# Earlier, reordered prefetch of the second expert's w1 pieces, per-tile write-back of the PLE projection, and a new heavy/light interleave for the expert order

A Trainium2 kernel in raw Bass, reviewed for correctness before it was run.

## The reference

~~~python
import math
import jax
import jax.numpy as jnp
from jax import lax
import numpy as np
D_MODEL = 1024
BATCH = 1
SEQ = 512
DEPTH = 1
CHUNK = 64
PLE_DIM = 256
SB_HEADS = 8
SB_HEAD_DIM = 64
SB_WIDTH = SB_HEADS * SB_HEAD_DIM
SGU_GROUPS = 8
SGU_WIDTH = 512
SGU_GROUP_DIM = SGU_WIDTH // SGU_GROUPS
SGU_BLOCK = 128
QBLK = 128
N_EXPERTS = 32
TOP_K = 4
D_EXPERT = 1024
SWIGLU_ALPHA = 1.702
SWIGLU_LIMIT = 7.0
MOE_BLOCK = 128
EPS = 1e-6
SPLITS = (SB_WIDTH, SB_WIDTH, SB_WIDTH, SGU_WIDTH, SGU_WIDTH, D_MODEL, D_MODEL)
IN_COLS = sum(SPLITS)
kernel_name = 'hybrid_stickbreak_sgu_moe_block'
def rmsnorm(x, g):
    xf = x.astype(jnp.float32)
    y = xf * lax.rsqrt(jnp.mean(xf * xf, axis=-1, keepdims=True) + EPS)
    return (y * g.astype(jnp.float32)).astype(x.dtype)
def layernorm(x, g):
    xf = x.astype(jnp.float32)
    mu = jnp.mean(xf, axis=-1, keepdims=True)
    var = jnp.mean(jnp.square(xf - mu), axis=-1, keepdims=True)
    return ((xf - mu) * lax.rsqrt(var + EPS) * g.astype(jnp.float32)).astype(x.dtype)
def stick_breaking_attention(q, k, v):
    S = q.shape[2]
    scale = 1.0 / math.sqrt(q.shape[-1])
    outs = []
    for qb in range(S // QBLK):
        L = (qb + 1) * QBLK
        qi = q[:, :, qb * QBLK:L]
        z = jnp.einsum('bhtd,bhsd->bhts', qi, k[:, :, :L]).astype(jnp.float32) * scale
        t_pos = qb * QBLK + jnp.arange(QBLK)
        s_pos = jnp.arange(L)
        mask = s_pos[None, :] < t_pos[:, None]
        log_1mb = jnp.where(mask, jax.nn.log_sigmoid(-z), 0.0)
        rest = lax.cumsum(log_1mb, axis=3, reverse=True) - log_1mb
        w = jnp.where(mask, jnp.exp(jax.nn.log_sigmoid(z) + rest), 0.0)
        outs.append(jnp.einsum('bhts,bhsd->bhtd', w.astype(v.dtype), v[:, :, :L]))
    return jnp.concatenate(outs, axis=2)
def spatial_gating(u, vs, norm_g, w_s, b_s):
    B, S, _ = u.shape
    u = jax.nn.gelu(u)
    vs = layernorm(jax.nn.gelu(vs), norm_g)
    pos = jnp.arange(SGU_BLOCK)
    cmask = (pos[None, :] // CHUNK) <= (pos[:, None] // CHUNK)
    w_m = jnp.where(cmask[None], w_s, 0.0).astype(vs.dtype)
    vg = vs.reshape(B, S // SGU_BLOCK, SGU_BLOCK, SGU_GROUPS, SGU_GROUP_DIM)
    sv = jnp.einsum('gts,bnsgc->bntgc', w_m, vg) + b_s.T[None, None, :, :, None]
    return u * sv.reshape(B, S, SGU_WIDTH)
def token_mixer(a, w_in, w_out_a, w_out_b, w_out, sgu_norm, sgu_w, sgu_b):
    B, S, _ = a.shape
    zz = a @ w_in
    idx = list(np.cumsum(SPLITS)[:-1])
    q, k, v, u, vs, ga, gb = jnp.split(zz, idx, axis=-1)
    heads = lambda t: t.reshape(B, S, SB_HEADS, SB_HEAD_DIM).transpose(0, 2, 1, 3)
    o_a = stick_breaking_attention(heads(q), heads(k), heads(v))
    o_a = o_a.transpose(0, 2, 1, 3).reshape(B, S, SB_WIDTH)
    o_b = spatial_gating(u, vs, sgu_norm, sgu_w, sgu_b)
    merged = jax.nn.sigmoid(ga) * (o_a @ w_out_a) + jax.nn.sigmoid(gb) * (o_b @ w_out_b)
    return merged @ w_out
def moe(c, w_router, b_router, w1, b1, w2, b2):
    B, S, D = c.shape
    T = B * S
    cf = c.reshape(T, D)
    logits = (cf @ w_router + b_router).astype(jnp.float32)
    top_vals, top_idx = lax.top_k(logits, TOP_K)
    gates = jax.nn.softmax(top_vals, axis=-1).astype(c.dtype)
    e_flat = top_idx.reshape(-1)
    g_flat = gates.reshape(-1)
    tok_flat = jnp.repeat(jnp.arange(T), TOP_K)
    order = jnp.argsort(e_flat)
    e_sorted = e_flat[order]
    counts = jnp.bincount(e_flat, length=N_EXPERTS)
    offsets = jnp.cumsum(counts) - counts
    padded = ((counts + MOE_BLOCK - 1) // MOE_BLOCK) * MOE_BLOCK
    pad_end = jnp.cumsum(padded)
    pad_off = pad_end - padded
    rank = jnp.arange(T * TOP_K) - offsets[e_sorted]
    dest = pad_off[e_sorted] + rank
    n_blocks = -(-(T * TOP_K + N_EXPERTS * (MOE_BLOCK - 1)) // MOE_BLOCK)
    n_slots = n_blocks * MOE_BLOCK
    slot_tok = jnp.zeros((n_slots,), jnp.int32).at[dest].set(tok_flat[order].astype(jnp.int32))
    slot_gate = jnp.zeros((n_slots,), c.dtype).at[dest].set(g_flat[order])
    starts = jnp.arange(n_blocks) * MOE_BLOCK
    block_e = jnp.minimum(jnp.sum(starts[:, None] >= pad_end[None, :], axis=1), N_EXPERTS - 1)
    xs = cf[slot_tok].reshape(n_blocks, MOE_BLOCK, D)
    def expert_block(args):
        xb, e = args
        hh = xb @ w1[e] + b1[e]
        x_glu = jnp.minimum(hh[:, ::2], SWIGLU_LIMIT)
        x_lin = jnp.clip(hh[:, 1::2], -SWIGLU_LIMIT, SWIGLU_LIMIT)
        act = x_glu * jax.nn.sigmoid(SWIGLU_ALPHA * x_glu) * (x_lin + 1.0)
        return act @ w2[e] + b2[e]
    ys = lax.map(expert_block, (xs, block_e)).reshape(n_slots, D)
    out = jnp.zeros((T, D), c.dtype).at[slot_tok].add(ys * slot_gate[:, None])
    return out.reshape(B, S, D)
def setup_inputs(seed: int = 0) -> dict:
    key = jax.random.key(seed)
    ks = jax.random.split(key, 24)
    f32 = jnp.float32
    nrm = lambda k, shape, s: jax.random.normal(k, shape, f32) * s
    gain = lambda k, shape: 1.0 + 0.02 * jax.random.normal(k, shape, f32)
    return {
        'x': jax.random.normal(ks[0], (BATCH, SEQ, D_MODEL), f32),
        'p': jax.random.normal(ks[1], (DEPTH, BATCH, SEQ, PLE_DIM), f32),
        'g_mix': gain(ks[2], (DEPTH, D_MODEL)),
        'w_in': nrm(ks[3], (DEPTH, D_MODEL, IN_COLS), D_MODEL ** -0.5),
        'w_out_a': nrm(ks[4], (DEPTH, SB_WIDTH, D_MODEL), SB_WIDTH ** -0.5),
        'w_out_b': nrm(ks[5], (DEPTH, SGU_WIDTH, D_MODEL), SGU_WIDTH ** -0.5),
        'w_out': nrm(ks[6], (DEPTH, D_MODEL, D_MODEL), D_MODEL ** -0.5),
        'sgu_norm': gain(ks[7], (DEPTH, SGU_WIDTH)),
        'sgu_w': nrm(ks[8], (DEPTH, SGU_GROUPS, SGU_BLOCK, SGU_BLOCK), SGU_BLOCK ** -0.5),
        'sgu_b': 1.0 + 0.02 * jax.random.normal(ks[9], (DEPTH, SGU_GROUPS, SGU_BLOCK), f32),
        'g_moe': gain(ks[10], (DEPTH, D_MODEL)),
        'w_router': nrm(ks[11], (DEPTH, D_MODEL, N_EXPERTS), D_MODEL ** -0.5),
        'b_router': nrm(ks[12], (DEPTH, N_EXPERTS), 0.01),
        'w1': nrm(ks[13], (DEPTH, N_EXPERTS, D_MODEL, 2 * D_EXPERT), D_MODEL ** -0.5),
        'b1': nrm(ks[14], (DEPTH, N_EXPERTS, 2 * D_EXPERT), 0.02),
        'w2': nrm(ks[15], (DEPTH, N_EXPERTS, D_EXPERT, D_MODEL), D_EXPERT ** -0.5),
        'b2': nrm(ks[16], (DEPTH, N_EXPERTS, D_MODEL), 0.02),
        'g_ple': gain(ks[17], (DEPTH, D_MODEL)),
        'w_ple_gate': nrm(ks[18], (DEPTH, D_MODEL, D_MODEL), D_MODEL ** -0.5),
        'w_ple_proj': nrm(ks[19], (DEPTH, PLE_DIM, D_MODEL), PLE_DIM ** -0.5),
        'g_final': gain(ks[20], (D_MODEL,)),
    }
def reference(x, p, g_mix, w_in, w_out_a, w_out_b, w_out, sgu_norm, sgu_w, sgu_b,
              g_moe, w_router, b_router, w1, b1, w2, b2, g_ple, w_ple_gate, w_ple_proj, g_final):
    h = x
    for i in range(DEPTH):
        a = rmsnorm(h, g_mix[i])
        h = h + token_mixer(a, w_in[i], w_out_a[i], w_out_b[i], w_out[i],
                            sgu_norm[i], sgu_w[i], sgu_b[i])
        c = rmsnorm(h, g_moe[i])
        h = h + moe(c, w_router[i], b_router[i], w1[i], b1[i], w2[i], b2[i])
        pg = jax.nn.sigmoid(rmsnorm(h, g_ple[i]) @ w_ple_gate[i])
        h = h + pg * (p[i] @ w_ple_proj[i])
    return rmsnorm(h, g_final)
_drawn_inputs = setup_inputs
def setup_inputs(seed=0):
    import zlib
    import numpy as np
    out = dict(_drawn_inputs(seed))
    spreads = {}
    factors = {'b1': 6.145, 'b2': 7.048, 'g_ple': 45.33, 'g_final': 8.691}
    for name, (base, spread) in spreads.items():
        noise = np.random.default_rng([zlib.crc32(name.encode()), seed]).standard_normal(out[name].shape)
        drawn = base * np.exp(spread * noise) if base else spread * noise
        out[name] = jnp.asarray(drawn.astype(out[name].dtype))
    for name, factor in factors.items():
        out[name] = (out[name] * factor).astype(out[name].dtype)
    return out
~~~

## The kernel before

This version passed the check below.

Parts that the change does not touch are left out, as marked.

~~~python
from contextlib import ExitStack
import concourse.bass as bass
from concourse import mybir
ALU = mybir.AluOpType
ACT = mybir.ActivationFunctionType
F32 = mybir.dt.float32
BF16 = mybir.dt.bfloat16
I32 = mybir.dt.int32
U32 = mybir.dt.uint32
AX_X = mybir.AxisListType.X
P = 128
EPS = 1e-6
SWIGLU_ALPHA = 1.702
SWIGLU_LIMIT = 7.0
TOP_K = 4
SLOTS = 64
SGU_CHUNK = 64
def hybrid_block(nc, x, p, g_mix, w_in, w_out_a, w_out_b, w_out, sgu_norm, sgu_w, sgu_b, g_moe, w_router,
                 b_router, w1, b1, w2, b2, g_ple, w_ple_gate, w_ple_proj, g_final, out, dbg=None):
    T, D = x.shape[1], x.shape[2]
    NT = T // P
    KD = D // P
    WIDTH = w_out_a.shape[1]
    KW = WIDTH // P
    HD = 64
    HP = WIDTH // (2 * HD)
    GROUPS = sgu_w.shape[1]
    E = w_router.shape[2]
    DE = w2.shape[2]
    PLE = p.shape[3]
    KP = PLE // P
    MAX_BLOCKS = (E * (SLOTS - 1) + T * TOP_K) // SLOTS
    NG = MAX_BLOCKS + 1
    ROWS = T + SLOTS
    CH = KD * WIDTH
    assert CH == 4096 and D == 1024 and DE == 1024 and NT == 4 and E == 32
    with ExitStack() as ctx:
        def sb(name, shape, dt=F32):
            return ctx.enter_context(nc.sbuf_tensor(name, shape, dt))
        def sem(name):
            return ctx.enter_context(nc.semaphore(name))
        c_rows = nc.dram_tensor("c_rows", (T, D), F32).ap()
        acc_rows = nc.dram_tensor("acc_rows", (ROWS, D), F32).ap()
        pp_rows = nc.dram_tensor("pp_rows", (T, D), F32).ap()
        pp_rows_v = pp_rows.rearrange("(t p) n -> p t n", p=P)
        acc_halves = acc_rows.rearrange("r (h n) -> (r h) n", h=2)
        arena = sb("arena", [P, 11 * CH])
# ... lines 48 to 82 left out
        g_mix_c = sb("g_mix_c", [P, KD])
        g_ple_c = sb("g_ple_c", [P, KD])
        sgu_g_c = sb("sgu_g_c", [P, KW])
        sgu_b_bc = out_work[:, 0:512].rearrange("p (g t) -> p g t", g=GROUPS // 2)
        b_router_bc = sb("b_router_bc", [P, E])
        w_router_sb = sb("w_router_sb", [P, KD, E])
        small = sb("small", [P, 64])
        bn6 = sb("bn6", [P, NT, 6])
        bn2 = sb("bn2", [P, NT, 2])
        iota_i = sb("iota_i", [P, NG], I32)
        iota_f = sb("iota_f", [P, NG])
        tok1_f = sb("tok1_f", [P, NT])
        pad_c = sb("pad_c", [P, 2])
        pad_i = sb("pad_i", [P, 6], I32)
        tok_idx = sb("tok_idx", [P, NG], I32)
        dst_idx = sb("dst_idx", [P, NG], I32)
        gate_tab = sb("gate_tab", [P, NG])
        cum_i = sb("cum_i", [P, E + 1], I32)
        side_i = sb("side_i", [P, E + 1], I32)
        perm_i = sb("perm_i", [P, E + 1], I32)
        g_idx = sb("g_idx", [SLOTS, 1], I32)
        s_idx = sb("s_idx", [P, 1], I32)
        g_moe_bc = xg
        place_terms = out_work[:, 0:3 * E + 1]
        place_col = out_work[:, 128:130]
        ATT = (NT + 3 + 2 + 1) * P
        att_e = [chunk(9, 0, ATT), chunk(9, ATT, ATT)]
        att_s = [chunk(9, 2 * ATT, ATT), act_work[:, 0:ATT]]
        sp_sum = [[chunk(9, 3 * ATT, 2 * P), out_work[:, 512:512 + P]],
                  [act_work[:, ATT:ATT + 2 * P], out_work[:, 512 + P:512 + 2 * P]]]
        cT = out_work[:, :].rearrange("p (k t) -> p k t", k=KD)
        route = chunk(9).rearrange("p (j n) -> p j n", j=NT * TOP_K)
        lg = sb("lg", [P, NT, E])
        top_v = sb("top_v", [P, NT, 8])
        top_i = sb("top_i", [P, NT, 8], U32)
        top_f = sb("top_f", [P, NT, 8])
        onehot = xT[:, :, :].rearrange("p k s -> p (k s)").rearrange("p (t k e) -> p t k e", t=NT, k=TOP_K)
        mask = sb("mask", [P, NT, E])
        mask_b = sb("mask_b", [P, NT, E], BF16)
        gates = sb("gates", [P, NT, TOP_K])
        gsum = sb("gsum", [P, NT])
        grec = sb("grec", [P, NT])
        nmax = sb("nmax", [P, NT])
        n_blk = sb("n_blk", [P, 2, E])
        cum_f = sb("cum_f", [P, E + 1])
        heavy = sb("heavy", [P, 6, E])
        n_heavy = sb("n_heavy", [P, 8])
        zeros_e = sb("zeros_e", [P, E])
        posm = sb("posm", [P, NT, E])
        pos = sb("pos", [P, NT * TOP_K])
        pos_i = sb("pos_i", [P, 3, NT * TOP_K], I32)
        pos_f = lg[:, 0, 0:2 * NT * TOP_K].rearrange("p (a j) -> p a j", a=2)
        load_i = pos_i[:, :, :].rearrange("p a j -> p (a j)")[:, 0:E]
        tab_t = mask[:, :, :].rearrange("p (a t) e -> p a (t e)", a=2)
        ps = ctx.enter_context(nc.psum_tensor("ps", [P, 8, 512], F32))
        place_sums = ps[:, 1, 0:3 * E + 1]
        s = {n: sem(n) for n in (
            "g_mix_in", "small_in", "g_bc_in", "wm_in", "bias_in", "x_again", "const_dve", "const_pool", "ident_ok",
            "sq_done", "rms_ok", "sqrt_done", "xn_ok", "xT_tr", "aT_act", "aT_dve", "wm_tr", "wmT_ok",
            "unit_done", "evac_act", "evac_dve", "z_done", "tri_done",
            "abs_ok", "ln_ok", "exp_ok", "sp_ok", "sp_masked", "w_ok", "w_masked",
            "ln_stats", "ln_std", "vs_ok", "ob_ok", "ob_tmp", "merged_ok", "oa_ok",
            "h_ok", "h_sq", "h_var", "h_std", "c_ok", "c_tr", "cT_ok", "logit_done", "c_written", "acc_done",
            "top_ok", "gexp_ok", "mask_ok", "rank_done", "route_ok", "place_ok", "place_done", "table_done", "first_ok", "tables_ok",
            "dve_step", "act_step", "pool_step", "bias_ok",
            "tx_done", "xg_in", "xT_ok", "hA_done", "hB_done", "glu_ok", "sig_ok", "act_ok",
            "tA_done", "actT_ok", "mm2lo_done", "y_done", "y_ok", "y_free", "sel_ok", "moe_step", "tx_turn", "dma_turn", "load_turn",
            "p_in", "p_tr", "pT_ok", "pp_done", "pp_ok", "pp_written", "pp_in", "t_sq", "t_var", "t_std", "t_rec",
            "h_tr", "hT_act", "hT_dve",
            "pg_done", "pg_sig", "h2_ok", "f_sq", "f_var", "f_std", "out_ok", "out_written",
        )}
        w1_in = [sem(f"w1_in_{j}") for j in range(4)]
        w2lo_in = [sem(f"w2lo_in_{j}") for j in range(2)]
        w2hi_in = [sem(f"w2hi_in_{j}") for j in range(2)]
        x_in = [sem(f"x_in_{t}") for t in range(NT)]
        ring_in = {c: sem(f"ring_in_{c}") for c in (2, 3, 6, 7)}
        GROUP_BUF = {"q": 2, "k": 3, "v": 6, "vs": 7, "u": 2, "ga0": 3, "ga1": 6, "gb0": 7, "gb1": 2,
                     "woa": 3, "wob": 2, "wo0": 7, "wo1": 6}
        LOAD_ORDER = ["q", "k", "v", "vs", "u", "ga0", "ga1", "gb0", "gb1", "woa", "wo1", "wo0", "wob"]
        COLS = {"q": 0, "k": 1, "v": 2, "u": 3, "vs": 4, "ga0": 5, "ga1": 6, "gb0": 7, "gb1": 8}
        fill = [(g, j) for g in ("vs", "u", "ga0", "ga1", "gb0", "gb1") for j in range(4)]
        units = [(g, j) for g in ("q", "k", "v") for j in range(4)]
        pe_plan = [("unit", u) for u in units]
        PER = len(fill) // HP // 2
        for hp in range(HP):
            pe_plan.append(("z", hp))
            pe_plan += [("unit", u) for u in fill[2 * PER * hp:2 * PER * hp + PER]]
            pe_plan.append(("tri", hp))
            pe_plan += [("unit", u) for u in fill[2 * PER * hp + PER:2 * PER * (hp + 1)]]
            pe_plan.append(("unit", ("out", hp)))
            if hp == 2:
                pe_plan += [("unit", ("sv", j)) for j in range(GROUPS // 2)]
            if hp == 0:
# ... lines 176 to 178 left out
        MIX_UNITS = len(units)
        units += [("wo", j) for j in range(2 * NT)]
        ON_ACT = ("q", "v", "vs", "u", "ga0", "ga1", "gb0", "gb1", "out")
# ... lines 182 to 205 left out
        OFF = {0: 0, 1: 512, 3: 896, 2: 1024}
# ... lines 207 to 215 left out
        pT = chunk(10, 3072, 1024).rearrange("p (k t) -> p k t", k=KP)
        pp_out = chunk(7).rearrange("p (t n) -> p t n", t=NT)
        wg = w1_buf[:, 0, 0]
        pp = chunk(8).rearrange("p (t n) -> p t n", t=NT)
# ... lines 220 to 228 left out
        def _(sp):
# ... lines 230 to 248 left out
                sp.dma_start(sgu_g_c[:], sgu_norm[0].rearrange("(k p) -> p k", p=P)).then_inc(s["small_in"], 16)
                sp.dma_start(g_ple_c[:], g_ple[0].rearrange("(k p) -> p k", p=P)).then_inc(s["small_in"], 16)
            for j in range(GROUPS):
                sp.dma_start(sgu_b_bc[64 * (j % 2):64 * (j % 2) + 64, j // 2, :],
                             sgu_b[0, j:j + 1, :].to_broadcast([64, P])).then_inc(s["small_in"], 16)
            sp.dma_start(b_router_bc[:], b_router[0:1, :].to_broadcast([P, E])).then_inc(s["small_in"], 16)
            sp.dma_start(w_router_sb[:], w_router[0].rearrange("(k p) e -> p k e", p=P)).then_inc(s["small_in"], 16)
            sp.dma_start(wm_raw, sgu_w[0].rearrange("g t s -> t g s")).then_inc(s["wm_in"], 16)
            for g in LOAD_ORDER[1:4]:
                load_group(g)
            sp.dma_start(g_moe_bc[:], g_moe[0:1, :].to_broadcast([P, D])).then_inc(s["g_bc_in"], 16)
            for i in range(3):
                sp.dma_start(bias_f32[32 * i:32 * i + 32, 0:2 * DE], b1[0]).then_inc(s["bias_in"], 16)
                sp.dma_start(bias_f32[32 * i:32 * i + 32, 2 * DE:3 * DE], b2[0]).then_inc(s["bias_in"], 16)
            for g in LOAD_ORDER[4:-1]:
                load_group(g)
            sp.wait_ge(s["unit_done"], unit_no[("out", HP - 1)])
            for t in range(NT):
                sp.dma_start(xs[:, t, :], x_v[:, t, :]).then_inc(s["x_again"], 16)
            load_group(LOAD_ORDER[-1])
            sp.wait_ge(s["ob_ok"], GROUPS // 2)
            sp.dma_start(wproj, w_ple_proj[0].rearrange("(k p) n -> p k n", p=P)).then_inc(s["p_in"], 16)
            sp.dma_start(p_sb, p[0, 0].rearrange("(t p) d -> p t d", p=P)).then_inc(s["p_in"], 16)
            def arrival(j, n):
                if j < 8:
                    return w1_in[j % 4], 16 * (2 * n + j // 4 + 1)
                return (w2lo_in if j < 10 else w2hi_in)[j % 2], 16 * (n + 1)
            def load_piece(j, e, side):
                k = slice(2 * (j % 4), 2 * (j % 4) + 2)
                if j < 8:
                    dst = w1_buf[:, side, j // 4, k, :]
                    src = w1_v[:, e, k, DE * (j // 4):DE * (j // 4 + 1)]
                else:
                    h2 = slice(2 * (j % 2), 2 * (j % 2) + 2)
                    dst = w2lo_buf[:, side, h2, :] if j < 10 else w2hi_buf[:, h2, :]
                    src = w2_v[:, e, 2 * (j - 8):2 * (j - 8) + 2, :]
                sp.dma_start(dst, src).then_inc(arrival(j, 0)[0], 16)
            def load_first(js, e):
                for i, j in enumerate(js):
                    if i >= 3:
                        sp.wait_ge(*arrival(js[i - 3], e))
                    load_piece(j, e, e)
            sp.wait_ge(s["merged_ok"], KD)
            sp.wait_ge(s["unit_done"], unit_no[("wob", KD - 1)])
            load_first(range(10), 0)
            sp.wait_ge(s["unit_done"], len(units))
            sp.wait_ge(s["acc_done"], 16 * (NT + 1))
            sp.wait_ge(s["c_ok"], NT)
            load_first(range(6), 1)
            for half in range(2):
                sp.wait_ge(s["pp_ok"], 2 * half + 2)
                if half:
                    sp.wait_ge(s["xg_in"], 16)
                sp.dma_start(pp_rows_v[:, 2 * half:2 * half + 2, :],
                             pp_out[:, 2 * half:2 * half + 2, :]).then_inc(s["pp_written"], 16)
            sp.wait_ge(s["pp_written"], 32)
            sp.wait_ge(s["tables_ok"], 1)
            load_first(range(6, 10), 1)
            first_expert = sp.value_load(perm_i[0:1, 0:1], min_val=0, max_val=1)
            for j in (10, 11):
                load_piece(j, first_expert, None)
            with sp.Fori(2, E) as pos_:
                two_back = sp.value_load(cum_i[0:1, bass.ds(pos_ - 1, 1)], min_val=1, max_val=MAX_BLOCKS)
                last_expert = sp.value_load(perm_i[0:1, bass.ds(pos_ - 1, 1)], min_val=0, max_val=E - 1)
                expert = sp.value_load(perm_i[0:1, bass.ds(pos_, 1)], min_val=0, max_val=E - 1)
                side = sp.value_load(side_i[0:1, bass.ds(pos_, 1)], min_val=0, max_val=1)
                AT = 4
                order = [(j, pos_) for j in range(AT)] + [(j, pos_ - 1) for j in (10, 11)] + \
                    [(j, pos_) for j in range(AT, 10)]
                seq = [(j, p_ - 1) for j, p_ in order[-3:]] + order
                for i, (j, p_) in enumerate(order):
                    if j == 0:
                        sp.wait_ge(s["hA_done"], two_back)
                    elif j == 4:
                        sp.wait_ge(s["hB_done"], two_back)
                    elif j == 8:
                        sp.wait_ge(s["mm2lo_done"], two_back)
                    elif j == 10:
                        sp.wait_ge(s["y_done"], two_back)
                    sp.wait_ge(*arrival(*seq[i]))
                    sp.sem_inc(s["load_turn"], 1)
                    load_piece(j, expert if j < 10 else last_expert, side)
            last_expert = sp.value_load(perm_i[0:1, E - 1:E], min_val=0, max_val=E - 1)
            one_back = sp.value_load(cum_i[0:1, E - 1:E], min_val=1, max_val=MAX_BLOCKS)
            sp.wait_ge(s["y_done"], one_back)
            sp.sem_inc(s["load_turn"], 1)
            for j in (10, 11):
                load_piece(j, last_expert, None)
            nb = sp.value_load(cum_i[0:1, E:E + 1], min_val=1, max_val=MAX_BLOCKS)
            wg_v = w_ple_gate[0].rearrange("(k p) n -> p k n", p=P)
            sp.wait_ge(s["hA_done"], nb)
            sp.dma_start(wg[:, :, 0:512], wg_v[:, :, 0:512]).then_inc(wg_in[0], 16)
            sp.wait_ge(s["acc_done"], 16 * (NT + 1) + nb * 16)
            for t in range(NT):
                sp.dma_start(hf[:, t, :], acc_rows[t * P:(t + 1) * P, :]).then_inc(acc_in[t], 16)
                if t == 1:
                    sp.dma_start(wg[:, :, 512:], wg_v[:, :, 512:]).then_inc(wg_in[1], 16)
            sp.dma_start(gf_bc, g_final.rearrange("(a d) -> a d", a=1).to_broadcast([P, D])).then_inc(s["pp_in"], 16)
            sp.dma_start(pp, pp_rows_v).then_inc(s["pp_in"], 16)
            for t in range(NT):
                for n in range(2):
                    sl = slice(512 * n, 512 * n + 512)
# ... lines 351 to 354 left out
        def _(pe):
# ... lines 356 to 509 left out
            def projection(t, n):
                if n == 0 and t > 1:
                    pe.wait_ge(s["pp_ok"], t - 1)
                for k in range(KP):
                    last = pe.matmul(ps[:, 4 + 2 * (t % 2) + n, :], pT[:, k, t * P:(t + 1) * P],
# ... lines 515 to 543 left out
            def act_transposes(g, b):
# ... lines 545 to 547 left out
                last.then_inc(s["tA_done"], 1)
            pe.wait_ge(s["xg_in"], 16)
            x_transposes()
            def experts_block(g, e, n_load, side):
                pe.wait_ge(s["sel_ok"], e + 1)
                pe.wait_ge(s["xT_ok"], g + 1)
                for b in range(2):
                    for half in range(2):
                        col = DE * b + 512 * half
                        pe.matmul(ps[64 * half:64 * half + 64, b, :], sel_cur[:, side, :], bias_sb[:, col:col + 512],
                                  start=True, stop=False, skip_group_check=True)
                    for k in range(KD):
                        if b == 1 and k == 4:
                            act_transposes(g, 0)
                        if k % 2 == 0:
                            pe.wait_ge(w1_in[k // 2], 32 * n_load + 16 * (b + 1))
                        for half in range(2):
                            last = pe.matmul(ps[64 * half:64 * half + 64, b, :], xT[:, k, :],
                                             w1_buf[:, side, b, k, 512 * half:512 * half + 512],
                                             start=False, stop=(k == KD - 1), skip_group_check=True)
                    last.then_inc(s["hA_done" if b == 0 else "hB_done"], 1)
                pe.wait_ge(s["xg_in"], 16 * g + 32)
                pe.sem_inc(s["tx_turn"], 1)
                x_transposes()
                pe.wait_ge(s["y_ok"], g + 1)
                for half in range(2):
                    col = 2 * DE + 512 * half
                    pe.matmul(ps[64 * half:64 * half + 64, 2, :], sel_cur[:, side, :],
                              bias_sb[:, col:col + 512], start=True, stop=False, skip_group_check=True)
                for b in range(2):
                    pe.wait_ge(s["actT_ok"], 2 * g + b + 1)
                    w2 = (w2lo_buf[:, side], w2hi_buf)[b]
                    for k in range(4):
                        if b == 0 and k == 2:
                            act_transposes(g, 1)
                        if k % 2 == 0:
                            if b == 0:
                                pe.wait_ge(w2lo_in[k // 2], 16 * n_load + 16)
                            else:
                                pe.wait_ge(w2hi_in[k // 2], 16 * e + 16)
                        for half in range(2):
                            last = pe.matmul(ps[64 * half:64 * half + 64, 2, :],
                                             actT[:, b, k % 2, 64 * (k // 2):64 * (k // 2) + 64],
                                             w2[:, k, 512 * half:512 * half + 512],
                                             start=False, stop=(b == 1 and k == 3), skip_group_check=True)
                    last.then_inc(s["mm2lo_done" if b == 0 else "y_done"], 1)
# ... lines 594 to 631 left out
        def _(act):
# ... lines 633 to 711 left out
            for t in range(NT):
                act.wait_ge(s["pp_done"], t + 1)
                act.activation(pp_out[:, t, :], ps[:, 4 + 2 * (t % 2):6 + 2 * (t % 2), :].rearrange("p b n -> p (b n)"),
                               ACT.Copy).then_inc(s["pp_ok"], 1)
            def x_copy():
                act.activation(xT[:, :, :].rearrange("p k s -> p (k s)"), ps[:, 3, :], ACT.Copy).then_inc(s["xT_ok"], 1)
# ... lines 718 to 763 left out
        def _(dve):
# ... lines 765 to 770 left out
            for t in range(NT):
# ... lines 772 to 775 left out
                link(dve.reciprocal(small[:, 16 + t:17 + t], small[:, 4 + t:5 + t]))
                dve.tensor_scalar(xs[:, t, :], xs[:, t, :], small[:, 16 + t:17 + t], None,
                                  ALU.mult).then_inc(s["xn_ok"], 1)
            dve.wait_ge(s["g_mix_in"], 16)
            dve.wait_ge(s["xT_tr"], 1)
            for k in range(1, KD, 2):
                dve.tensor_scalar(aT[:, k, :], ps[:, k, :], g_mix_c[:, k:k + 1], None, ALU.mult).then_inc(s["aT_dve"], 1)
            dve.wait_ge(s["small_in"], 16 * (4 + GROUPS))
            dve.wait_ge(s["wm_tr"], 1)
# ... lines 785 to 810 left out
            def sigmoid(u):
# ... lines 812 to 814 left out
                gt = (gateA if g[1] == "a" else gateB)[:, 4 * int(g[2]) + j, :]
                link(dve.tensor_scalar(gt, gt, 1.0, None, ALU.add))
                link(dve.reciprocal(gt, gt))
            for kind, a in pe_plan:
# ... lines 819 to 822 left out
                elif kind == "unit" and a == ("vs", 3):
                    dve.wait_ge(s["evac_act"], evac_of[a][1])
                    for t in range(NT):
                        link(dve.bn_stats(bn6[:, t, :], vs[:, t, :]))
                        link(dve.bn_aggr(bn2[:, t, :], bn6[:, t, :]))
                    dve.tensor_scalar(small[:, 8:12], bn2[:, :, 1], EPS, None, ALU.add).then_inc(s["ln_stats"], 1)
                elif kind == "ln":
                    dve.wait_ge(s["ln_std"], 1)
                    link(dve.reciprocal(small[:, 56:60], small[:, 12:16]))
                    for t in range(NT):
                        dve.tensor_scalar(vs[:, t, :], vs[:, t, :], bn2[:, t, 0:1], small[:, 56 + t:57 + t],
                                          ALU.subtract, ALU.mult).then_inc(s["vs_ok"], 1)
                elif kind == "z":
                    zs = [ps[:, 3 * i:3 * i + 3, :].rearrange("p b n -> p (b n)")[:, 0:ATT] for i in range(2)]
                    for i in range(2):
                        dve.wait_ge(s["ln_ok"], 2 * a + i + 1)
                        dve.scalar_tensor_tensor(out=att_s[i], in0=zs[i], scalar=0.0, in1=att_e[i],
                                                 op0=ALU.max, op1=ALU.add).then_inc(s["sp_ok"], 1)
            dve.wait_ge(s["x_again"], 16 * NT)
            dve.wait_ge(s["g_bc_in"], 16)
# ... lines 843 to 851 left out
                dve.tensor_scalar(small[:, 24 + t:25 + t], small[:, 20 + t:21 + t], 1.0 / D, EPS, ALU.mult,
                                  ALU.add).then_inc(s["h_var"], 1)
                dve.wait_ge(s["h_std"], t + 1)
                link(dve.reciprocal(small[:, 60 + t % 2:61 + t % 2], small[:, 28 + t:29 + t]))
                dve.scalar_tensor_tensor(out=xs[:, t, :], in0=h[:, t, :], scalar=small[:, 60 + t % 2:61 + t % 2],
                                         in1=g_moe_bc[:, :], op0=ALU.mult, op1=ALU.mult).then_inc(s["c_ok"], 1)
            dve.wait_ge(s["const_pool"], 1)
            link(dve.tensor_copy(iota_f[:, :], iota_i[:, :]))
            for ts in (range(NT - 1), range(NT - 1, NT)):
                sl = slice(ts[0], ts[-1] + 1)
                dve.wait_ge(s["logit_done"], ts[-1] + 1)
                for t in ts:
                    last = dve.tensor_tensor(lg[:, t, :], logit_ps(t), b_router_bc[:, :], ALU.add)
                link(last)
                for t in ts:
                    last = dve.max(top_v[:, t, :], lg[:, t, :])
                link(last)
                dve.tensor_scalar(nmax[:, sl], top_v[:, sl, 0], -1.0, None, ALU.mult).then_inc(s["top_ok"], 1)
                for t in ts:
                    last = dve.max_index(top_i[:, t, :], top_v[:, t, :], lg[:, t, :])
                link(last)
                link(dve.tensor_copy(top_f[:, sl, :], top_i[:, sl, :]))
                for t in ts:
                    last = dve.tensor_tensor(onehot[:, t, :, :],
                                             top_f[:, t, 0:TOP_K].unsqueeze(2).to_broadcast([P, TOP_K, E]),
                                             iota_f[:, 0:E].unsqueeze(1).to_broadcast([P, TOP_K, E]), ALU.is_equal)
                link(last)
                for t in ts:
                    last = dve.tensor_reduce(mask[:, t, :], onehot[:, t, :, :].rearrange("p k e -> p e k"), AX_X,
                                             ALU.add)
                link(last)
                dve.tensor_copy(mask_b[:, sl, :], mask[:, sl, :]).then_inc(s["mask_ok"], 1)
            dve.wait_ge(s["gexp_ok"], 1)
            link(dve.reciprocal(grec[:, :], gsum[:, :]))
            link(dve.tensor_tensor(gates[:, :, :], gates[:, :, :], grec[:, :].unsqueeze(2).to_broadcast([P, NT, TOP_K]),
                                   ALU.mult))
            place, nb = mask[:, 0, :], mask[:, 1, :]
            dve.wait_ge(s["rank_done"], 1)
            cnt = ps[:, 2, NT * E:(NT + 1) * E]
            link(dve.tensor_scalar(n_blk[:, 1, :], cnt, float(SLOTS), 1.0, ALU.is_gt, ALU.add))
            for j in range(2, T // SLOTS):
                link(dve.scalar_tensor_tensor(out=nb if j == T // SLOTS - 1 else n_blk[:, j % 2, :], in0=cnt,
                                              scalar=float(SLOTS * j), in1=n_blk[:, (j - 1) % 2, :],
                                              op0=ALU.is_gt, op1=ALU.add))
            N2 = E - 2
            hv, cnt_h, hi_n, lo_n, t0, t1 = (heavy[:, i, 2:E] for i in range(6))
            n_h, n_l, n_m, x_h, x_h1 = (n_heavy[:, i:i + 1] for i in range(5))
            link(dve.tensor_scalar(hv, nb[:, 2:E], 1.0, None, ALU.is_gt))
            link(dve.tensor_tensor_scan(cnt_h, zeros_e[:, 2:E], hv, 0.0, ALU.add, ALU.add))
            dve.tensor_copy(n_h, heavy[:, 1, E - 1:E])
            link(dve.tensor_scalar(n_l, heavy[:, 1, E - 1:E], -1.0, float(N2), ALU.mult, ALU.add))
            link(dve.tensor_tensor(n_m, n_h, n_l, ALU.min))
            link(dve.tensor_tensor(x_h, n_h, n_m, ALU.subtract))
            dve.tensor_scalar(x_h1, x_h, -1.0, None, ALU.add)
            dve.tensor_tensor(hi_n, cnt_h, hv, ALU.subtract)
            dve.tensor_tensor(place[:, 0:1], nb[:, 1:2], nb[:, 0:1], ALU.is_lt)
            link(dve.tensor_tensor(place[:, 1:2], nb[:, 1:2], nb[:, 0:1], ALU.is_ge))
            link(dve.tensor_tensor(lo_n, iota_f[:, 0:N2], hi_n, ALU.subtract))
            dve.tensor_scalar(t0, hi_n, x_h1, 0.0, ALU.subtract, ALU.max)
            link(dve.tensor_scalar(t1, lo_n, n_m, None, ALU.min))
            dve.tensor_tensor(t0, t0, hi_n, ALU.add)
            link(dve.scalar_tensor_tensor(out=t1, in0=t1, scalar=x_h, in1=lo_n, op0=ALU.add, op1=ALU.add))
            link(dve.tensor_tensor(t0, t0, t1, ALU.subtract))
            link(dve.tensor_tensor(t0, t0, hv, ALU.mult))
            link(dve.scalar_tensor_tensor(out=place[:, 2:E], in0=t0, scalar=2.0, in1=t1, op0=ALU.add, op1=ALU.add))
            link(dve.tensor_tensor(mask[:, 2:4, :], mask[:, 0:2, :], ident[:, 0:E].unsqueeze(1).to_broadcast([P, 2, E]),
                                   ALU.mult))
            link(dve.tensor_reduce(place_col, mask[:, 2:4, :], AX_X, ALU.add))
            p_place, p_blocks = place_col[:, 0:1], place_col[:, 1:2]
            dve.tensor_scalar(place_terms[:, 0:E], place, p_place, p_blocks, ALU.is_gt, ALU.mult)
            dve.tensor_scalar(place_terms[:, E:2 * E + 1], iota_f[:, 0:E + 1], p_place, p_blocks, ALU.is_gt, ALU.mult)
            link(dve.tensor_scalar(place_terms[:, 2 * E + 1:3 * E + 1], iota_f[:, 0:E], p_place, tok1_f[:, 0:1],
                                   ALU.is_equal, ALU.mult))
            dve.sem_inc(s["place_ok"], 1)
            dve.wait_ge(s["place_done"], 1)
            link(dve.tensor_scalar(mask[:, 2, :], place_sums[:, 0:E], -float(SLOTS), None, ALU.mult))
            link(dve.tensor_tensor(posm[:, :, :], ps[:, 2, 0:NT * E].rearrange("p (t e) -> p t e", t=NT),
                                   mask[:, 2, :].unsqueeze(1).to_broadcast([P, NT, E]), ALU.add))
            dve.wait_ge(s["c_written"], 16 * NT)
            for t in range(NT):
                last = dve.tensor_tensor(onehot[:, t, :, :], onehot[:, t, :, :],
                                         posm[:, t, :].unsqueeze(1).to_broadcast([P, TOP_K, E]), ALU.mult)
            link(last)
            link(dve.tensor_reduce(pos[:, :], onehot[:, :, :, :].rearrange("p t k e -> p (t k) e"), AX_X, ALU.add))
            link(dve.tensor_copy(pos_i[:, 0, :], pos[:, :]))
            link(dve.tensor_scalar(pos_i[:, 1, :], pos_i[:, 0, :], 6, None, ALU.arith_shift_right))
            link(dve.tensor_scalar(pos_i[:, 2, :], pos_i[:, 0, :], SLOTS - 1, None, ALU.bitwise_and))
            link(dve.tensor_copy(pos_f[:, :, :], pos_i[:, 1:3, :]))
            for t in range(NT):
                ks = slice(TOP_K * t, TOP_K * t + TOP_K)
                shape = [P, TOP_K, NG]
                io = iota_f[:, :].unsqueeze(1).to_broadcast(shape)
                hot = route[:, ks, P:P + NG]
                for d in range(2):
                    dve.tensor_tensor(route[:, ks, SLOTS * d:SLOTS * d + SLOTS], io,
                                      pos_f[:, 1, ks].unsqueeze(2).to_broadcast(shape), ALU.is_equal)
                link(dve.tensor_tensor(hot, io, pos_f[:, 0, ks].unsqueeze(2).to_broadcast(shape), ALU.is_equal))
                link(dve.tensor_tensor(route[:, ks, P + NG:P + 2 * NG], hot,
                                       gates[:, t, :].unsqueeze(2).to_broadcast(shape), ALU.mult))
                dve.tensor_scalar(hot, hot, tok1_f[:, t:t + 1], None, ALU.mult).then_inc(s["route_ok"], 1)
            dve.tensor_scalar(cum_i[:, :], place_sums[:, E:2 * E + 1], -1.0, None, ALU.mult)
            link(dve.tensor_scalar(cum_f[:, 0:E], place_sums[:, 2 * E + 1:3 * E + 1], -1.0, -1.0, ALU.mult, ALU.add))
            link(dve.tensor_scalar(side_i[:, :], iota_f[:, 0:E + 1], cum_f[:, 0:1], None, ALU.add))
            link(dve.tensor_scalar(side_i[:, :], side_i[:, :], 1, None, ALU.bitwise_and))
            dve.tensor_copy(load_i[:, 2:E], iota_i[:, 2:E])
            dve.tensor_copy(load_i[:, 0:2], cum_f[:, 0:2])
            dve.memset(perm_i[:, E:E + 1], 0)
            dve.tensor_copy(perm_i[:, 0:E], cum_f[:, 0:E])
            dve.wait_ge(s["table_done"], 1)
            tab = ps[:, 0, 0:NG]
            dve.tensor_scalar(g_idx[:, :], ps[0:SLOTS, 0, 0:1], -1.0, 0.0, ALU.add, ALU.max).then_inc(s["first_ok"], 1)
            dve.tensor_scalar(tok_idx[:, :], tab, -1.0, 0.0, ALU.add, ALU.max)
            dve.tensor_copy(gate_tab[:, :], ps[:, 0, NG:2 * NG])
            dve.tensor_scalar(tab_t[:, 0, :], tab, 0.0, pad_c[:, 0:1], ALU.is_equal, ALU.mult)
# ... lines 966 to 969 left out
            STEPS = 10
            def experts_block(g):
                for b in range(2):
                    hh = ps[:, b, :].rearrange("p (n two) -> p n two", two=2)
                    dve.wait_ge(s["hA_done" if b == 0 else "hB_done"], g + 1)
                    dve.tensor_scalar(glu[:, b, :], hh[:, :, 0], SWIGLU_LIMIT, None, ALU.min).then_inc(s["glu_ok"], 1)
                    dve.tensor_scalar(lin[:, b, :], hh[:, :, 1], SWIGLU_LIMIT, -SWIGLU_LIMIT, ALU.min,
                                      ALU.max).then_inc(s["moe_step"], 1)
                    dve.wait_ge(s["sig_ok"], 2 * g + b + 1)
                    dve.tensor_tensor(glu[:, b, :], glu[:, b, :], sig[:, b, :], ALU.mult).then_inc(s["moe_step"], 1)
# ... lines 980 to 983 left out
                dve.wait_ge(s["acc_done"], 16 * g + 16 * (NT + 1))
                dve.tensor_scalar(y_sb[:, :], ps[:, 2, :], gate_tab[:, bass.ds(g, 1)], None,
                                  ALU.mult).then_inc(s["y_ok"], 1)
            def selector(e):
# ... lines 988 to 998 left out
            def hT_copy(t):
                dve.wait_ge(s["h_tr"], t + 1)
                for k in range(KD // 2, KD):
                    last = dve.tensor_scalar(hT[t][:, k, :], ps[:, tr_bank(t) + 1, (k % 4) * P:(k % 4 + 1) * P],
                                             g_ple_c[:, k:k + 1], None, ALU.mult)
                last.then_inc(s["hT_dve"], 1)
            hT_copy(0)
# ... lines 1006 to 1032 left out
        def _(pool):
# ... lines 1034 to 1046 left out
            link(pool.affine_select(out=tri[:], in_=tri[:], pattern=[[-1, P]], compare_op=ALU.is_ge, fill=0.0,
                                    base=0, channel_multiplier=1))
            link(pool.affine_select(out=upper_b[:], in_=upper_b[:], pattern=[[1, P]], compare_op=ALU.is_gt, fill=0.0,
                                    base=0, channel_multiplier=-1))
            for j in range(3):
# ... lines 1052 to 1055 left out
            link(pool.iota(pad_i[:, 0:NT], pattern=[[P, NT]], base=1, channel_multiplier=1))
            for half in range(2):
                sl = slice(64 * half, 64 * half + 64)
                link(pool.iota(pad_i[sl, 4:5], pattern=[[1, 1]], base=2 * T + 2, channel_multiplier=2))
                link(pool.iota(pad_i[sl, 5:6], pattern=[[1, 1]], base=half - 2, channel_multiplier=0))
            pool.tensor_copy(tok1_f[:, :], pad_i[:, 0:NT])
            link(pool.tensor_copy(pad_c[:, :], pad_i[:, 4:6]))
# ... lines 1063 to 1065 left out
            for j in (1, 2):
                for r in range(j, 3):
                    rows = slice(32 * r, 32 * r + 32)
                    link(pool.tensor_tensor(bias_f32[rows, :], bias_f32[rows, :], bias_sb[rows, :], ALU.subtract))
                    link(pool.tensor_copy(bias_sb[rows, :], bias_f32[rows, :]))
            pool.sem_inc(s["bias_ok"], 1)
            pool.dma_start(acc_rows[T:ROWS, :], x[0, 0:SLOTS, :]).then_inc(s["acc_done"], 16)
            def mask_diagonals(a):
                for t in range(NT):
                    d = a[:, OFF[t]:OFF[t] + P]
                    last = pool.affine_select(out=d, in_=d, pattern=[[1, P]], compare_op=ALU.is_gt, fill=0.0,
                                              base=0, channel_multiplier=-1)
                return last
# ... lines 1079 to 1096 left out
            def gather():
                pool.indirect_dma_start(out=xg[0:SLOTS, :], out_offset=None, in_=c_rows,
                                        in_offset=bass.IndirectOffsetOnAxis(ap=g_idx[:, 0:1], axis=0),
                                        ).then_inc(s["xg_in"], 16)
            pool.wait_ge(s["c_written"], 16 * NT)
            pool.wait_ge(s["first_ok"], 1)
# ... lines 1103 to 1111 left out
            def scatter(g, n):
# ... lines 1113 to 1117 left out
                pool.indirect_dma_start(out=acc_halves, out_offset=bass.IndirectOffsetOnAxis(ap=s_idx[:, 0:1], axis=0),
                                        in_=y_sb[:, :], in_offset=None, compute_op=ALU.add).then_inc(s["acc_done"], 16)
            gather_next(0, 1)
            n_all = pool.value_load(cum_i[0:1, E:E + 1], min_val=E, max_val=MAX_BLOCKS)
# ... lines 1122 to 1125 left out
_INS = ["x", "p", "g_mix", "w_in", "w_out_a", "w_out_b", "w_out", "sgu_norm", "sgu_w", "sgu_b", "g_moe", "w_router",
        "b_router", "w1", "b1", "w2", "b2", "g_ple", "w_ple_gate", "w_ple_proj", "g_final"]
def kernel(**inputs):
# ... lines 1129 to 1134 left out
    for name in _INS:
        a = _np.ascontiguousarray(inputs[name])
        arrays[f"in_{name}_dram"] = a
        args.append(nc.dram_tensor(f"in_{name}_dram", a.shape, _mybir.dt.from_np(a.dtype), kind="ExternalInput").ap())
    shape = inputs["x"].shape
    args.append(nc.dram_tensor("out_0_dram", shape, _mybir.dt.float32, kind="ExternalOutput").ap())
# ... lines 1141 to 1144 left out
~~~

## The change

The change starts loading the second expert's weights as soon as the output-projection units are done. The pieces whose arena space is already free go first, and the pieces that must wait for the residual rows come later. The PLE projection is written to DRAM tile by tile as each tile is evacuated, and the wait for the first gather moves behind those writes. On the Vector engine the placement formula flips the light/heavy alternation after the eighth pair and drops one helper column, so `n_heavy` shrinks to four columns.

~~~diff
--- before.py
+++ after.py
@@ -125,9 +125,9 @@
         nmax = sb("nmax", [P, NT])
         n_blk = sb("n_blk", [P, 2, E])
         cum_f = sb("cum_f", [P, E + 1])
         heavy = sb("heavy", [P, 6, E])
-        n_heavy = sb("n_heavy", [P, 8])
+        n_heavy = sb("n_heavy", [P, 4])
         zeros_e = sb("zeros_e", [P, E])
         posm = sb("posm", [P, NT, E])
         pos = sb("pos", [P, NT * TOP_K])
         pos_i = sb("pos_i", [P, 3, NT * TOP_K], I32)
@@ -291,18 +291,17 @@
             sp.wait_ge(s["merged_ok"], KD)
             sp.wait_ge(s["unit_done"], unit_no[("wob", KD - 1)])
             load_first(range(10), 0)
             sp.wait_ge(s["unit_done"], len(units))
+            load_first((0, 1, 4, 5), 1)
             sp.wait_ge(s["acc_done"], 16 * (NT + 1))
             sp.wait_ge(s["c_ok"], NT)
-            load_first(range(6), 1)
-            for half in range(2):
-                sp.wait_ge(s["pp_ok"], 2 * half + 2)
-                if half:
-                    sp.wait_ge(s["xg_in"], 16)
-                sp.dma_start(pp_rows_v[:, 2 * half:2 * half + 2, :],
-                             pp_out[:, 2 * half:2 * half + 2, :]).then_inc(s["pp_written"], 16)
-            sp.wait_ge(s["pp_written"], 32)
+            load_first((2, 3), 1)
+            for t in range(NT):
+                sp.wait_ge(s["pp_ok"], t + 1)
+                sp.dma_start(pp_rows_v[:, t, :], pp_out[:, t, :]).then_inc(s["pp_written"], 16)
+            sp.wait_ge(s["xg_in"], 16)
+            sp.wait_ge(s["pp_written"], 16 * NT)
             sp.wait_ge(s["tables_ok"], 1)
             load_first(range(6, 10), 1)
             first_expert = sp.value_load(perm_i[0:1, 0:1], min_val=0, max_val=1)
             for j in (10, 11):
@@ -894,23 +893,25 @@
                                               scalar=float(SLOTS * j), in1=n_blk[:, (j - 1) % 2, :],
                                               op0=ALU.is_gt, op1=ALU.add))
             N2 = E - 2
             hv, cnt_h, hi_n, lo_n, t0, t1 = (heavy[:, i, 2:E] for i in range(6))
-            n_h, n_l, n_m, x_h, x_h1 = (n_heavy[:, i:i + 1] for i in range(5))
+            n_h, n_l, n_m, x_h = (n_heavy[:, i:i + 1] for i in range(4))
+            half_pairs = N2 / 4 + 0.0
             link(dve.tensor_scalar(hv, nb[:, 2:E], 1.0, None, ALU.is_gt))
             link(dve.tensor_tensor_scan(cnt_h, zeros_e[:, 2:E], hv, 0.0, ALU.add, ALU.add))
             dve.tensor_copy(n_h, heavy[:, 1, E - 1:E])
             link(dve.tensor_scalar(n_l, heavy[:, 1, E - 1:E], -1.0, float(N2), ALU.mult, ALU.add))
             link(dve.tensor_tensor(n_m, n_h, n_l, ALU.min))
-            link(dve.tensor_tensor(x_h, n_h, n_m, ALU.subtract))
-            dve.tensor_scalar(x_h1, x_h, -1.0, None, ALU.add)
+            dve.tensor_tensor(x_h, n_h, n_m, ALU.subtract)
             dve.tensor_tensor(hi_n, cnt_h, hv, ALU.subtract)
             dve.tensor_tensor(place[:, 0:1], nb[:, 1:2], nb[:, 0:1], ALU.is_lt)
             link(dve.tensor_tensor(place[:, 1:2], nb[:, 1:2], nb[:, 0:1], ALU.is_ge))
             link(dve.tensor_tensor(lo_n, iota_f[:, 0:N2], hi_n, ALU.subtract))
-            dve.tensor_scalar(t0, hi_n, x_h1, 0.0, ALU.subtract, ALU.max)
-            link(dve.tensor_scalar(t1, lo_n, n_m, None, ALU.min))
-            dve.tensor_tensor(t0, t0, hi_n, ALU.add)
+            dve.tensor_scalar(t0, hi_n, x_h, None, ALU.subtract)
+            link(dve.scalar_tensor_tensor(out=t1, in0=lo_n, scalar=half_pairs, in1=lo_n, op0=ALU.is_gt, op1=ALU.add))
+            dve.scalar_tensor_tensor(out=t0, in0=t0, scalar=half_pairs, in1=t0, op0=ALU.is_le, op1=ALU.add)
+            link(dve.tensor_scalar(t1, t1, n_m, None, ALU.min))
+            dve.scalar_tensor_tensor(out=t0, in0=t0, scalar=0.0, in1=hi_n, op0=ALU.max, op1=ALU.add)
             link(dve.scalar_tensor_tensor(out=t1, in0=t1, scalar=x_h, in1=lo_n, op0=ALU.add, op1=ALU.add))
             link(dve.tensor_tensor(t0, t0, t1, ALU.subtract))
             link(dve.tensor_tensor(t0, t0, hv, ALU.mult))
             link(dve.scalar_tensor_tensor(out=place[:, 2:E], in0=t0, scalar=2.0, in1=t1, op0=ALU.add, op1=ALU.add))
~~~

## The check

The check is the build for the chip, then a run in the instruction-level simulator with its race detector on. The run must end, and the outputs must be finite and agree with the reference within bounds. The ways it can end:

A. it passes
B. a data race: two accesses to the same memory (SBUF, PSUM or DRAM) that nothing orders, a PSUM bank conflict among them
C. a semaphore race: a wait that different increments can meet, or an increment or clear that is not ordered with a wait and can change what the wait sees
D. deadlock or hang: instructions wait on each other for ever, whether the build finds the cycle, the simulator stops, or the run times out
E. NaN or inf turns up in an output or on the way
F. wrong values: finite, but they differ from the reference by more than the check allows
G. a read of memory that was never written or still holds another tile's data, or an access out of bounds
H. the build refuses the kernel: no space, an operand or instruction that the hardware rules do not allow, or a check of the builder such as low-precision accumulation
I. the chip stops the program with an error

## The review, before the run

**w1 arrival semaphores (most doubtful).** `arrival(j, n)` gives pieces j and j+4 the same semaphore: `return w1_in[j % 4], 16 * (2 * n + j // 4 + 1)`. For n = 1, piece 0 should take `w1_in[0]` from 32 to 48 and piece 4 from 48 to 64. Pieces 1 and 5 share `w1_in[1]` in the same way.

`load_first` only waits when `i >= 3`. With consecutive pieces, piece j+4 was issued only after piece j had been waited for. The old `range(6)` issued 4 after waiting for 0 and 1, and issued 5 after waiting for 2.

`load_first((0, 1, 4, 5), 1)` breaks that spacing:
- i = 0: piece 0, on `w1_in[0]`.
- i = 1: piece 1, on `w1_in[1]`.
- i = 2: piece 4, on `w1_in[0]`, with no wait. Piece 0 is still in flight.
- i = 3: `sp.wait_ge(w1_in[0], 48)`, with 32 increments outstanding from two transfers, then piece 5 behind an unconfirmed piece 1.

The wait for 48 means "piece 0 landed", but any 16 of the 32 outstanding increments meet it. The Trainium skill's DMA: Bandwidth & Descriptors page describes this case: engines finish independently, so two transfers in flight on one semaphore can satisfy an intermediate count before the first has landed.

PE relies on the same intermediate value: `pe.wait_ge(w1_in[k // 2], 32 * n_load + 16 * (b + 1))` is 48 for b = 0 and n_load = 1. Elsewhere the visible code uses separate semaphores (`w2lo_in`, `acc_in[t]`) or waits for a total (`small_in`, `x_again`).

One point argues for a pass. The old code issued piece 7 of n = 1 after piece 3 without waiting for `w1_in[3]`, and it passed. There, however, a later SP transfer (`pp_written`) was waited for in between, so the two were not in flight together. If the detector treats one queue as completing in order, the new code passes too.

**Arena reuse.** Pieces 6 and 7 of side 1 cover `chunk(7)` (`pp_out`). By the same layout, pieces 0,1 / 2,3 / 4,5 fall on chunks 4 / 5 / 6. Chunk 6 held `wo1`, which is free at `unit_done` = `len(units)`. Only pieces 2,3 still wait for `acc_done` and `c_ok`, which fits the residual rows being in chunk 5. Chunk 4's last user is in omitted lines, so some risk of a data race remains.

**PLE write-back.** Each tile's DMA follows `pp_ok >= t + 1`. Four DMAs give 64, and `16 * NT` = 64 is a total, so it is unambiguous. Pieces 6,7 follow that wait. Moving the `xg_in` wait adds no cycle, because the gather needs `c_written` and `first_ok`, and neither visibly depends on these SP writes.

**Placement arithmetic.** `half_pairs` = 30/4 = 7.5. Let m = hi_n − x_h for heavy experts and j = lo_n for light ones.
- m < 0: position hi_n.
- m in 0..7: x_h + 2m + 1; paired light j in 0..7: x_h + 2j.
- m ≥ 8: x_h + 2m; paired light j ≥ 8: x_h + 2j + 1.
- j ≥ n_m: x_h + n_m + j.

For n_m = 15 the pair positions are 0..29, each once. For n_m ≤ 8 the result equals the old one. It is a permutation in every case, so `perm_i` remains valid.

**Vector-engine ordering.** `x_h` and `hi_n` are covered by the link on `place[:, 1:2]`. The first `t0` is covered by the link on the new `t1`, the second by the link on the `min`, and the third by the link on the following `t1`. Every dependent read has a link before it, in the pattern the old code used. Four `n_heavy` columns match four uses. Operands are fp32 with values below 2^24, and immediate scalars in `scalar_tensor_tensor` are already used here.

**Least trust:** the `(0, 1, 4, 5)` order combined with the three-back wait in `load_first`.

Chances: A 35%, B 8%, C 50%, D 2%, E 0.5%, F 2%, G 1%, H 1%, I 0.5%.

Forecast: C

## The result

The version failed with a semaphore race.

~~~text
SemaphoreRace: SP (I-131) waits for semaphore $202 w1_in_0 >= 48, which can be met by SP (I-127) (incremented it to 48) and also by SP (I-129) (incremented it to 64): on hardware the wait may pass after either.
~~~

## The repair

A later version passed the same check. Against the failing version:

~~~diff
--- before.py
+++ after.py
@@ -277,28 +277,28 @@
                 k = slice(2 * (j % 4), 2 * (j % 4) + 2)
                 if j < 8:
                     dst = w1_buf[:, side, j // 4, k, :]
                     src = w1_v[:, e, k, DE * (j // 4):DE * (j // 4 + 1)]
                 else:
                     h2 = slice(2 * (j % 2), 2 * (j % 2) + 2)
                     dst = w2lo_buf[:, side, h2, :] if j < 10 else w2hi_buf[:, h2, :]
                     src = w2_v[:, e, 2 * (j - 8):2 * (j - 8) + 2, :]
                 sp.dma_start(dst, src).then_inc(arrival(j, 0)[0], 16)
-            def load_first(js, e):
+            def load_first(js, e, ahead=3):
                 for i, j in enumerate(js):
-                    if i >= 3:
-                        sp.wait_ge(*arrival(js[i - 3], e))
+                    if i >= ahead:
+                        sp.wait_ge(*arrival(js[i - ahead], e))
                     load_piece(j, e, e)
             sp.wait_ge(s["merged_ok"], KD)
             sp.wait_ge(s["unit_done"], unit_no[("wob", KD - 1)])
             load_first(range(10), 0)
             sp.wait_ge(s["unit_done"], len(units))
-            load_first((0, 1, 4, 5), 1)
+            load_first((0, 1, 4, 5), 1, 2)
             sp.wait_ge(s["acc_done"], 16 * (NT + 1))
             sp.wait_ge(s["c_ok"], NT)
             load_first((2, 3), 1)
             for t in range(NT):
                 sp.wait_ge(s["pp_ok"], t + 1)
                 sp.dma_start(pp_rows_v[:, t, :], pp_out[:, t, :]).then_inc(s["pp_written"], 16)
             sp.wait_ge(s["xg_in"], 16)
             sp.wait_ge(s["pp_written"], 16 * NT)
             sp.wait_ge(s["tables_ok"], 1)
~~~

## Which parts matter

Each of these was run through the same check:

- only the part of the repair at lines 286 to 289 (from `def load_first(js, e):`) of the failing version: failed with a semaphore race, as before

## Why

**The rule the code depends on.** `arrival(j, n)` returns `w1_in[j % 4], 16 * (2 * n + j // 4 + 1)`. Pieces j and j+4 therefore share one semaphore, and the lower piece is recognised by an intermediate value. That value identifies the lower piece only if the lower one's arrival is established before the higher piece is issued.

`load_first` waits for the piece three places back (`if i >= 3:`). With consecutive pieces in one call the two sharers stand four places apart, so the lower is confirmed first. In `load_first((0, 1, 4, 5), 1)` they stand two places apart, so a window of three is too wide.

**The arithmetic for `w1_in[0]`.**
- The loads for expert 0 bring it to 32. The wait for piece 4 in `load_first(range(10), 0)` confirms that value.
- At i = 0, piece 0 of expert 1 is issued and accounts for 32 to 48.
- At i = 1, piece 1 is issued on `w1_in[1]`.
- At i = 2, piece 4 is issued with no wait before it and accounts for 48 to 64.
- At i = 3, SP waits for `arrival(0, 1)`, which is `w1_in[0] >= 48`.

At that wait both transfers may be in flight on the same semaphore. This is the tool's message: the wait for `w1_in_0 >= 48` can be met by the increment to 48 and also by the one to 64. Among the SP waits shown, only this one asks for 48 on `w1_in[0]`.

Piece 5 is likewise issued without a wait for piece 1 on `w1_in[1]`. SP has no wait for 48 there. PE does, in `pe.wait_ge(w1_in[k // 2], 32 * n_load + 16 * (b + 1))`, with `n_load` = 1 and b = 0. The message names only the SP wait, so whether PE's waits would be reported as well is not settled.

**What removes it.** The effective line is `load_first((0, 1, 4, 5), 1, 2)`. With `ahead` = 2, SP waits for `w1_in[0] >= 48` before it issues piece 4, and for `w1_in[1] >= 48` before it issues piece 5. When each wait runs, only one transfer is outstanding on its semaphore, so only one increment can meet it. PE's waits for 48 on `w1_in[0]` and `w1_in[1]` also become unambiguous, because 64 cannot be approached there before 48 has been observed. This cures the ordering and does not merely hide it from the check.

The edit to `load_first` itself only adds the parameter. Its default of 3 leaves every existing call unchanged, and the run with that part alone failed as before. The new call needs the parameter, so the two edits belong together. The call change without the parameter is not run.

**What has nothing to do with it.** The per-tile `pp_rows` writes, the moved `xg_in` wait, the placement arithmetic and the smaller `n_heavy` are all untouched by the repair. The repaired version passes with them in place.

Piece 6 follows piece 2, and piece 7 follows piece 3, with no direct wait in `load_first`. However, SP waits for the later `pp_written` transfers in between, and the passing run shows that the check accepts this.

## On a chip

Possibly: the Trainium skill's page "DMA: Bandwidth & Descriptors" says that two DMAs in flight on one semaphore can satisfy an intermediate count before the first has fully landed. Passing the SP wait early only issues piece 5 sooner, but PE's wait for the same 48 could then admit matmuls on stale w1 weights. By the code PE reaches that wait only after the first gather, so actual damage looks unlikely in time, though no line shown excludes it and no chip run is shown.

## The review in hindsight

The review was right, and the deciding step was walking `load_first((0, 1, 4, 5), 1)` index by index: "i = 2: piece 4, on `w1_in[0]`, with no wait. Piece 0 is still in flight." It then gave the exact semaphore and value of the tool's message, 48 on `w1_in[0]` with 32 increments outstanding. Comparing this with the old `range(6)` order showed how the same helper had kept pieces 4 and 5 behind the confirmed pieces 0 and 1.

It left 35% on a pass, partly on the thought that a detector might treat one queue as completing in order. The run shows that a wait for an intermediate count, with two unconfirmed transfers on its semaphore, was reported even though SP issued both. The contrast it drew with the old piece 3 and piece 7, where a later transfer is waited for in between, held up. The repaired version keeps that pattern and passes.

Its remaining suspicion about arena reuse is answered for this check by the passing repair, which loads the same pieces at the same early point.

## What to carry to other kernels

When several DMAs share a semaphore and are told apart by intermediate counts, compare two distances: how far apart the sharers are issued, and how far back the issuer's throttle waits. The throttle, or another wait of the issuer, must confirm the earlier sharer before the later one is issued. Reordering the transfers can break this without touching any wait, so recompute it for every new issue order passed to a helper. The consumer's waits on those intermediate values need the same examination as the issuer's.
